# A change to a kernel

A Trainium2 kernel in raw Bass. Each change is traced through the code before it is run; then its result is given, and at the end why.

## The inputs

From the reference program:

~~~python
D_MODEL = 1024
BATCH = 1
SEQ = 512
DEPTH = 1
DEC_BATCH = 8
DEC_SEQ = 1
PAST_LEN = 4096
PAGE_SIZE = 128
N_META = 16
RWKV_WIDTH = D_MODEL // 2
RWKV_HEAD_DIM = 64
RWKV_HEADS = RWKV_WIDTH // RWKV_HEAD_DIM
DECAY_LORA = 64
AAA_LORA = 64
GATE_LORA = 128
SHIFT_WIDTH = 3 * RWKV_WIDTH + DECAY_LORA + AAA_LORA + GATE_LORA
LNX_EPS = 64e-5
RET_WIDTH = D_MODEL // 2
RET_HEADS = 4
RET_KEY_DIM = RET_WIDTH // RET_HEADS
RET_VAL_DIM = RET_WIDTH // RET_HEADS
RET_CHUNK = 128
ROPE_BASE = 10000.0
IN_WIDTH = SHIFT_WIDTH + 4 * RET_WIDTH + 2 * D_MODEL
N_GROUPS = 4
EXPERTS_PER_GROUP = 4
N_EXPERTS = N_GROUPS * EXPERTS_PER_GROUP
TOP_K = 2
EXPERT_FF = 256
RMS_EPS = 1e-6
kernel_name = "rwkv7_retention_hier_moe_step"
F32 = jnp.float32
_drawn_inputs = setup_inputs
def setup_inputs(seed: int = 0) -> dict:
    key = jax.random.key(seed)
    ks = jax.random.split(key, 40)
    n = lambda i, shape, s: jax.random.normal(ks[i], shape, F32) * s
    L = DEPTH
    return {
        'x_prompt': n(0, (BATCH, SEQ, D_MODEL), 1.0),
        'x_sample': n(1, (DEC_BATCH, DEC_SEQ, D_MODEL), 1.0),
        'state_wkv': n(2, (L, DEC_BATCH, RWKV_HEADS, RWKV_HEAD_DIM, RWKV_HEAD_DIM), 1.0),
        'state_shift': n(3, (L, DEC_BATCH, SHIFT_WIDTH), 1.0),
        'state_ret': n(4, (L, DEC_BATCH, RET_HEADS, RET_KEY_DIM, RET_VAL_DIM), 0.5),
        'meta_tokens': n(5, (N_META, D_MODEL), 1.0),
        'norm1_g': 1.0 + n(6, (L, D_MODEL), 0.05),
        'w_in': n(7, (L, D_MODEL, IN_WIDTH), D_MODEL ** -0.5),
        'shift_mu': jax.random.uniform(ks[8], (L, SHIFT_WIDTH), F32),
        'decay_w0': jax.random.uniform(ks[9], (L, RWKV_WIDTH), F32, -6.0, 1.0),
        'decay_up': n(10, (L, DECAY_LORA, RWKV_WIDTH), 0.1),
        'aaa_a0': n(11, (L, RWKV_WIDTH), 0.1),
        'aaa_up': n(12, (L, AAA_LORA, RWKV_WIDTH), 0.5 * AAA_LORA ** -0.5),
        'gate_up': n(13, (L, GATE_LORA, RWKV_WIDTH), GATE_LORA ** -0.5),
        'k_k': 0.85 + n(14, (L, RWKV_WIDTH), 0.05),
        'k_a': 1.0 + n(15, (L, RWKV_WIDTH), 0.05),
        'r_k': n(16, (L, RWKV_HEADS, RWKV_HEAD_DIM), 0.1),
        'lnx_w': 1.0 + n(17, (L, RWKV_WIDTH), 0.05),
        'lnx_b': n(18, (L, RWKV_WIDTH), 0.01),
        'w_branch_a': n(19, (L, RWKV_WIDTH, D_MODEL), RWKV_WIDTH ** -0.5),
        'w_branch_b': n(20, (L, RET_WIDTH, D_MODEL), RET_WIDTH ** -0.5),
        'w_out': n(21, (L, D_MODEL, D_MODEL), D_MODEL ** -0.5),
        'norm2_g': 1.0 + n(22, (L, D_MODEL), 0.05),
        'router_group_w': n(23, (L, D_MODEL, N_GROUPS), D_MODEL ** -0.5),
        'router_group_b': n(24, (L, N_GROUPS), 0.01),
        'router_expert_w': n(25, (L, D_MODEL, N_EXPERTS), D_MODEL ** -0.5),
        'router_expert_b': n(26, (L, N_EXPERTS), 0.01),
        'expert_w_gate': n(27, (L, N_EXPERTS, D_MODEL, EXPERT_FF), D_MODEL ** -0.5),
        'expert_w_up': n(28, (L, N_EXPERTS, D_MODEL, EXPERT_FF), D_MODEL ** -0.5),
        'expert_w_down': n(29, (L, N_EXPERTS, EXPERT_FF, D_MODEL), EXPERT_FF ** -0.5),
        'final_norm_g': 1.0 + n(30, (D_MODEL,), 0.05),
    }
def setup_inputs(seed=0):
    import zlib
    import numpy as np
    out = dict(_drawn_inputs(seed))
    spreads = {}
    factors = {'lnx_b': 5.41, 'router_group_b': 7.312, 'router_expert_b': 8.0}
    for name, (base, spread) in spreads.items():
        noise = np.random.default_rng([zlib.crc32(name.encode()), seed]).standard_normal(out[name].shape)
        drawn = base * np.exp(spread * noise) if base else spread * noise
        out[name] = jnp.asarray(drawn.astype(out[name].dtype))
    for name, factor in factors.items():
        out[name] = (out[name] * factor).astype(out[name].dtype)
    return out
~~~

## The kernel

This version passes the check below. Parts that the changes do not touch are left out, as marked.

~~~python
import math
from contextlib import ExitStack
import numpy as np
import concourse.bass as bass
from concourse import mybir
F32 = mybir.dt.float32
I32 = mybir.dt.int32
BF16 = mybir.dt.bfloat16
ALU = mybir.AluOpType
ACT = mybir.ActivationFunctionType
AX = mybir.AxisListType
P = 128
D = 1024
KD = D // P
META, SEQ, NB = 16, 512, 8
TP = META + SEQ
T = TP + NB
HT = T // 2
PAST = 4096
NP = 4
RH = 4
C = 64
CHUNKS = [(c * C, min(C, TP - c * C)) for c in range((TP + C - 1) // C)]
LEVELS = [1, 2, 4, 8, 16, 32]
DECAY = math.exp(-0.5)
EPS = 1e-6
LNX_EPS = 64e-5
NE, NG, EPG, FF = 16, 4, 4, 256
SLOTS = P
TT = (T + P - 1) // P
LASTT = T - (TT - 1) * P
ROUNDS = (T + SLOTS - 1) // SLOTS
ROWS = NE * SLOTS
SHIFT_TILES = 14
RET0, GA0, GB0 = 14, 30, 38
VEC = {}
# ... lines 37 to 41 left out
NVEC = _n
CON = {}
# ... lines 44 to 50 left out
NCON = _n
NKEEP = CON["perm"][0]
def constants():
    t = np.zeros((P, NCON), np.float32)
    def put(name, a):
        o, w = CON[name]
        a = np.asarray(a, np.float32).reshape(a.shape[0], -1)
        t[:a.shape[0], o:o + w] = a
# ... lines 59 to 80 left out
    def half(b, r, c):
        return (r // (2 * b) == c // (2 * b)) & (r // b % 2 == 1) & (c // b % 2 == 0)
# ... lines 83 to 94 left out
    put("expert", np.broadcast_to(np.arange(NE), (P, NE)))
    return t
GAMMA = [float(1.0 - 2.0 ** (-5.0 - h)) for h in range(RH)]
RB = []
for _h in range(RH):
    for _r in range(2):
        _js = [j for j in range(TT) if j * P < (_r + 1) * (TP // 2)]
        for _j in _js:
            _i0 = max(_r * (TP // 2), _j * P)
            RB.append((_h, _r, _j, _i0, (_r + 1) * (TP // 2), _j == _js[0], _j == _js[-1]))
PARTS = {"j_proj": 4, "j_bb": 2}
def order():
    s = [("j_norm", 0, 0), ("j_norm", 0, 1)]
    def proj(m):
        return [("j_proj", m, 0), ("j_proj", m, 1)]
    for j in range(12):
        s += proj(RET0 + j)
        if 1 <= j <= 8:
            s += [("j_rope", j - 1, 0), ("j_rope", j - 1, 1)]
    s += [("j_vt", t) for t in range(TT)] + [("j_kt", t) for t in range(TT)]
    for h in range(RH):
        s += [("rs_v", h), ("j_proj", RET0 + 12 + h, 0), ("rs_a", h), ("j_proj", RET0 + 12 + h, 1), ("rs_b", h)]
    s += [("j_ros", h) for h in range(RH)] + [("j_rst", h) for h in range(RH)]
    for n in range(len(RB)):
        s.append(("j_score", n))
        if n:
            s.append(("att", n - 1))
    s += [("att", len(RB) - 1)] + [("osq", h) for h in range(RH)] + [("phase2",)]
    for n, m in enumerate([12, 13, 4, 5, 6, 7, 0, 1, 2, 3, 8, 9, 10, 11]):
        s += proj(m)
        if n < RH:
            s += [("j_orms", n, 0), ("j_orms", n, 1)]
# ... lines 127 to 139 left out
    def parts(st, n):
        return [("pre", st, i) for i in range(n - 1)] + [st]
    for m in range(8):
        for st in proj(GB0 + m):
            fill += parts(st, PARTS["j_proj"])
        for hf in range(2):
            fill += parts(("j_bb", m, hf), PARTS["j_bb"])
    for m in range(8):
        for st in proj(GA0 + m):
            fill += parts(st, PARTS["j_proj"])
    small = []
    budget = [0]
    def take(n=1):
        out = []
        for _ in range(n):
            if fill:
                out.append(fill.pop(0))
            if small and budget[0] and (not fill or fill[0][0] == "pre" and fill[0][2] == 0):
                out.append(small.pop(0))
                budget[0] -= 1
        return out
    def whole():
        out = []
        while fill and not (fill[0][0] == "pre" and fill[0][2] == 0):
            out += take()
        return out
# ... lines 166 to 170 left out
    for c, (_, w) in enumerate(CHUNKS):
# ... lines 172 to 206 left out
STEPS = order()
JOBS = {s: n for n, s in enumerate([s for s in STEPS if s[0].startswith("j_")])}
KINDS = {"j_proj": "in", "j_bb": "bb"}
WTILES = []
# ... lines 211 to 213 left out
WIDX = {(k, m, h): n for n, (k, m, hs) in enumerate(WTILES) for h in hs}
NW = 3
def bank_of(step):
    return JOBS[step] % 2
def hybrid_step(nc, I, O):
    with ExitStack() as ctx:
        E = ctx.enter_context
        sem_names = set()
        def sem(name):
            assert name not in sem_names
            sem_names.add(name)
            return E(nc.semaphore(name))
        NARENA = 52020
        arena = E(nc.sbuf_tensor("arena", [P, NARENA], F32))
        top = [0]
        def at(n, *dims, start=None):
            if start is None:
                start = top[0]
                top[0] += n
            assert start + n <= NARENA, (start, n)
            a = arena[:, start:start + n]
            if len(dims) == 2:
                return a.rearrange("p (a b) -> p a b", a=dims[0])
            if len(dims) == 3:
                return a.rearrange("p (a b c) -> p a b c", a=dims[0], b=dims[1])
            if len(dims) == 4:
                return a.rearrange("p (a b c d) -> p a b c d", a=dims[0], b=dims[1], c=dims[2])
            return a
        con = at(NKEEP)
        vec = at(NVEC)
        up_wa = at(512)
        up_g = at(512)
# ... lines 246 to 250 left out
        base = top[0]
        con1 = at(NCON - NKEEP)
        ret = at(16 * T, 16, T)
        v_tok = at(TT * 512, TT, RH, P)
# ... lines 255 to 292 left out
        stp = at(NP * C, NP, C)
        w_ba = at(KD * NP * P, KD, NP, P, start=raw0)
        ws = at(2048, NP, NB, 64)
        t1 = at(512, NB, 64)
        t2 = at(512, NB, 64)
        wsmp = at(NP * NB, NP, NB)
        mg0 = top[0]
        merged = at(KD * T, KD, T)
        sga = at(KD * T, KD, T)
        sh = at(SHIFT_TILES * 9, SHIFT_TILES, 9)
        eps = at(1)
        lnx_eps = at(1)
        shs = at(SHIFT_TILES * NB, SHIFT_TILES, NB)
        shd = at(SHIFT_TILES * NB, SHIFT_TILES, NB)
        def cc(name, *dims, rows=P):
            o, w = CON[name]
            a = con[0:rows, o:o + w] if o < NKEEP else con1[0:rows, o - NKEEP:o - NKEEP + w]
            if len(dims) == 2:
                return a.rearrange("p (a b) -> p a b", a=dims[0])
            if len(dims) == 3:
                return a.rearrange("p (a b c) -> p a b c", a=dims[0], b=dims[1])
            return a
        def vv(name, i):
            o = VEC[name] + i
            return vec[:, o:o + 1]
        ident, bones, ones, perm = cc("ident"), cc("bones"), cc("ones"), cc("perm")
        psum = E(nc.psum_tensor("psum", [P, 4096], F32))
        def bank(b, n=512, rows=P):
            return psum[0:rows, 512 * b:512 * b + n]
        s_load = sem("s_load")
        s_load2 = sem("s_load2")
        s_x = [sem(f"s_xin{i}") for i in range(KD // 2)]
        s_w = [sem(f"s_w{i}") for i in range(NW)]
        s_job = sem("s_job")
        s_free = [sem(f"s_free{i}") for i in range(2)]
        s_act = sem("s_act")
        s_dve = sem("s_dve")
        s_pool = sem("s_pool")
        s_sq = sem("s_sq")
        s_rms = sem("s_rms")
        s_u = sem("s_u")
        s_raw = sem("s_raw")
        s_shift = sem("s_shift")
        s_sig = sem("s_sig")
        s_kq = sem("s_kq")
        s_vb = sem("s_vb")
        s_rsp = sem("s_rsp")
        s_sn = sem("s_sn")
        s_roq = sem("s_roq")
        s_od = sem("s_od")
        s_osq = sem("s_osq")
        s_on = sem("s_on")
        s_ys = sem("s_ys")
        s_ph = sem("s_ph")
        s_smr = sem("s_smr")
        s_ws = sem("s_ws")
# ... lines 349 to 351 left out
        s_lin = sem("s_lin")
        s_kkt = sem("s_kkt")
        s_kks = sem("s_kks")
        s_kkd = sem("s_kkd")
# ... lines 356 to 388 left out
        def job(step):
            return JOBS[step]
        def job_done(eng, step):
            eng.wait_ge(s_job, JOBS[step] + 1)
        def job_read(eng, step):
            n = JOBS[step]
            eng.wait_ge(s_free[n % 2], n // 2 + 1)
        def job_ps(step, n=HT, rows=P):
            return bank(JOBS[step] % 2, n, rows)
        def cols(hf):
            return slice(hf * HT, (hf + 1) * HT)
        NCH = len(CHUNKS)
        NLEV = [sum(1 for b in LEVELS[1:] if b < w) for _, w in CHUNKS]
        LEV0 = [sum(NLEV[:c]) for c in range(NCH)]
        def wk(c, s):
            t0, w = CHUNKS[c]
            return t0, w, slice(64 * s, 64 * s + 64), slice(64 * s, 64 * s + w)
        def bc(a, n):
            return a.unsqueeze(len(a.shape)).broadcast_to(list(a.shape) + [n])
        def pairs(a):
            return a.unsqueeze(1).broadcast_to([a.shape[0], NP] + list(a.shape[1:]))
        NWE = 4
# ... lines 411 to 430 left out
        NYG = 4
# ... lines 432 to 437 left out
        NS = TT * (1 + NG)
# ... lines 439 to 457 left out
        oneb = E(nc.sbuf_tensor("oneb", [P, P], BF16))
        trib = E(nc.sbuf_tensor("trib", [P, P], BF16))
        selb = E(nc.sbuf_tensor("selb", [P, TT, NE], BF16))
        toke = E(nc.sbuf_tensor("toke", [P, 2, 2, TT, NE], BF16))
        onehot = E(nc.sbuf_tensor("onehot", [P, 2 * TT, SLOTS], BF16))
        d_i = E(nc.sbuf_tensor("d_i", [P, 2, TT], I32))
        c_w = E(nc.sbuf_tensor("c_w", [P, 2, TT], F32))
        place = E(nc.sbuf_tensor("place", [P, 2, TT], F32))
        d_f = E(nc.sbuf_tensor("d_f", [P, 2, TT], F32))
        in_r = E(nc.sbuf_tensor("in_r", [P, 2, TT], F32))
        cw_r = E(nc.sbuf_tensor("cw_r", [P, 2, TT], F32))
        dcl = E(nc.sbuf_tensor("dcl", [P, 2, TT], F32))
        n_rounds = E(nc.sbuf_tensor("n_rounds", [P, 1], I32))
        ids = E(nc.sbuf_tensor("ids", [P, NE], I32))
        eps2 = E(nc.sbuf_tensor("eps2", [P, 1], F32))
        fs = E(nc.sbuf_tensor("fs", [P, 2 * TT], F32))
        u2_dram = nc.dram_tensor("u2_rows", [T, D], F32, kind="Internal").ap()
        y_dram = nc.dram_tensor("y_rows", [ROWS, D], F32, kind="Internal").ap()
# ... lines 476 to 496 left out
        def rows_of(t):
            return LASTT if t == TT - 1 else P
        def u2_rows(t):
            return (yo if t // 2 == 1 else u2b)[0:rows_of(t), t % 2, :]
        def load_expert(eng, e):
            eng.dma_start(we[e % NWE][:, 0:4096], I["w_gu"][e]).then_inc(s_we[e % NWE], 16)
            eng.dma_start(we[e % NWE][:, 4096:6144], I["w_dn"][e]).then_inc(s_we[e % NWE], 16)
# ... lines 504 to 545 left out
            run(v.tensor_reduce(sm[:, TT:NS], ex[:, TT:NS, :], AX.X, ALU.add))
            run(v.reciprocal(sm, sm))
            tt(gw, ga, bc(sm[:, 0:TT], 4))
            tt(ex[:, TT:NS, :], ex[:, TT:NS, :], bc(sm[:, TT:NS], 4))
            tt(wts.rearrange("p t (g e) -> p (t g) e", g=NG), ex[:, TT:NS, :],
               bc(gw.rearrange("p t g -> p (t g)"), 4))
            tt(tq, ff, wts.unsqueeze(1).broadcast_to([P, 2, TT, NE]))
            run(v.tensor_reduce(c_w[:, :, :], tq, AX.X, ALU.add))
        mixer = nc.Block()
        block = mixer.__enter__()
        @block.sync
        def _(sp):
            for k in range(0, KD, 2):
                sp.dma_start(u[:, k:k + 2, :], I["x"][:, k:k + 2, :]).then_inc(s_x[k // 2], 16)
            sp.dma_start(con, I["con"][:, 0:NKEEP]).then_inc(s_load, 16)
            sp.dma_start(vec, I["vec"]).then_inc(s_load, 16)
            def tables():
                for dst, src in ((con1, I["con"][:, NKEEP:NCON]), (shs, I["sh0"]), (up_wa, I["up_wa"]),
                                 (up_g, I["up_g"])):
                    sp.dma_start(dst, src).then_inc(s_load2, 16)
            def weights(i):
                kind, m, _ = WTILES[i]
                if i >= NW:
                    k0, m0, h0 = WTILES[i - NW]
                    job_done(sp, (k0, m0, h0[-1]))
                nk = KD if kind == "j_proj" else NP
                sp.dma_start(wt[:, i % NW, 0:nk, :], I["w_" + KINDS[kind]][m]).then_inc(s_w[i % NW], 16)
            for i in range(len(WTILES)):
                if i == 1:
                    tables()
                if i == NW:
                    sp.dma_start(s_new, I["rets0"]).then_inc(s_rets, 16)
                if i == 16 + NW:
                    sp.wait_ge(s_sn, RH)
                    sp.wait_ge(s_roq, RH)
                    sp.dma_start(O["rets"], s_new).then_inc(s_out, 16)
                    for h in range(RH):
                        job_read(sp, ("j_rst", h))
                    sp.dma_start(O["retp"], ret_st).then_inc(s_out, 16)
                if i == 16 + 8:
                    sp.wait_ge(s_ph, 1)
                    sp.dma_start(ws, I["wkv0"]).then_inc(s_sld, 16)
                weights(i)
            sp.wait_ge(s_st, NCH + 1)
            sp.wait_ge(s_ps, 2 * NCH)
            sp.dma_start(w_ba, I["w_ba"].rearrange("m p k c -> p m k c")).then_inc(s_ba, 16)
            sp.dma_start(O["wkvp"], st[:, NCH % 2]).then_inc(s_out, 16)
            sp.wait_ge(s_raw, SHIFT_TILES)
            sp.dma_start(O["shift"], sh).then_inc(s_out, 16)
            sp.wait_ge(s_ws, NP)
            sp.dma_start(O["wkvs"], ws).then_inc(s_out, 16)
            sp.wait_ge(s_ys, NP)
            for i in range(2):
                m = slice(4 * i, 4 * i + 4)
                sp.dma_start(w_out[:, m], I["w_out"][m].rearrange("m p k c -> p m k c")).then_inc(s_wo[i], 16)
                if i == 0:
                    for q in range(2):
                        job_done(sp, ("j_proj", GA0 + 7, q))
                    sp.dma_start(u, I["x"]).then_inc(s_xr, 16)
                    for dst, src in ((wr, I["w_r"]), (bias, I["b_r"])):
                        sp.dma_start(dst, src).then_inc(d_ld, 16)
            sp.wait_ge(s_out, 16 * 5)
            for hf in range(2):
                job_read(sp, ("j_ba", 7, hf))
            sp.dma_start(g_row, I["gfrow"]).then_inc(d_ld, 16)
            for e in range(2):
                load_expert(sp, e)
            for q in range(2):
                job_done(sp, ("j_out", 6 + q, 1))
            for e in range(2, NWE):
                load_expert(sp, e)
        @block.tensor
        def _(pe):
            mm = nc.tensor.matmul
            def open_job(step):
                n = JOBS[step]
                if n >= 2:
                    pe.wait_ge(s_free[n % 2], n // 2)
                return job_ps(step)
            def products(step, nk, rhs, part=None):
                kind, m, hf = step
                np_ = PARTS.get(kind)
                ps = job_ps(step) if part else open_job(step)
                i = WIDX[step]
                if hf == WTILES[i][2][0] and not part:
                    pe.wait_ge(s_w[i % NW], 16 * (i // NW + 1))
                for k in range(nk) if part is None else range(part * nk // np_, (part + 1) * nk // np_):
                    if step == ("j_proj", RET0, 0):
                        pe.wait_ge(s_u, k + 1)
                    if step == ("j_proj", RET0, 1) and k == 0:
                        pe.wait_ge(s_u, 2 * KD)
                    last = mm(ps, wt[:, i % NW, k, :], rhs[:, k, cols(hf)], start=(k == 0), stop=(k == nk - 1))
                if part is None or part == np_ - 1:
                    last.then_inc(s_job, 1)
            pe.wait_ge(s_load, 32)
            halved = [s_[1] for s_ in STEPS if s_[0] == "pre"]
            for step in STEPS:
                kind = step[0]
                if kind == "j_norm":
                    ps = open_job(step)
                    for k in range(KD):
                        if step[2] == 0:
                            pe.wait_ge(s_sq, k + 1)
                        last = mm(ps, ones, merged[:, k, cols(step[2])], start=(k == 0), stop=(k == KD - 1))
                    last.then_inc(s_job, 1)
                elif kind == "j_proj":
                    products(step, KD, u, PARTS[kind] - 1 if step in halved else None)
                elif kind == "pre":
                    if step[1] == ("j_bb", 0, 0):
                        pe.wait_ge(s_on, RH)
                    _, whole_step, part = step
                    products(whole_step, *((KD, u) if whole_step[0] == "j_proj" else (NP, ret_o)), part)
                elif kind == "j_rope":
                    _, j, hf = step
                    if j == 0:
                        pe.wait_ge(s_load2, 64)
                    job_read(pe, ("j_proj", RET0 + j, hf))
                    ps = open_job(step)
                    mm(ps, perm, ret[:, j, cols(hf)], start=True, stop=True).then_inc(s_job, 1)
                elif kind in ("j_vt", "j_kt"):
# ... lines 666 to 669 left out
                    if kind == "j_vt":
                        job_read(pe, ("j_proj", RET0 + 11, 0))
                        job_read(pe, ("j_proj", RET0 + 11, 1))
                    else:
                        pe.wait_ge(s_kq, 16)
                    for h in range(RH):
                        src = ret[:, (8 if kind == "j_vt" else 4) + h, t * P:t * P + n]
                        last = nc.tensor.transpose(ps[:, h * P:(h + 1) * P], src, ident)
                    last.then_inc(s_job, 1)
                elif kind == "rs_a":
                    h = step[1]
                    pe.wait_ge(s_vb, h + 1)
                    if h:
                        pe.wait_ge(s_sn, h)
                    job_read(pe, ("j_kt", TT - 1))
                    for q in range(2):
# ... lines 686 to 688 left out
                elif kind == "rs_b":
                    h = step[1]
                    pe.wait_ge(s_sn, h + 1)
                    if h:
                        pe.wait_ge(s_od, h)
                    for q in range(2):
                        last = mm(bank(6 + q, 512, NB), ret[:, h, TP:T], s_new[:, h, 4 * q:4 * q + 4, :],
                                  start=True, stop=True)
                    last.then_inc(s_roq, 1)
                elif kind == "j_ros":
                    h = step[1]
                    open_job(step)
                    pe.wait_ge(s_od, h + 1)
                    mm(job_ps(step, NB), o_smp[0:NB, h, :], ident[0:NB, 0:NB], start=True,
                       stop=True).then_inc(s_job, 1)
# ... lines 704 to 709 left out
                elif kind == "att":
# ... lines 711 to 713 left out
                    g = 2 * h + r
                    if first and g >= 2:
                        pe.wait_ge(s_atf[g % 2], g // 2)
                    job_read(pe, ("j_score", b))
# ... lines 718 to 729 left out
                elif kind == "j_orms":
                    ps = open_job(step)
                    pe.wait_ge(s_osq, step[1] + 1)
                    mm(ps, ones, tmp[:, step[1], cols(step[2])], start=True, stop=True).then_inc(s_job, 1)
                elif kind == "j_lora":
# ... lines 735 to 741 left out
                elif kind in ("j_kkn", "j_bon"):
                    _, p, hf = step
                    ps = open_job(step)
                    pe.wait_ge(s_kkt if kind == "j_kkn" else s_bont, p + 1)
                    mm(ps, bones, tmp[:, p, cols(hf)],
                       start=True, stop=True).then_inc(s_job, 1)
# ... lines 748 to 875 left out
                elif kind in ("j_ba", "j_out"):
                    _, m, hf = step
                    w, nk, x = (w_ba, NP, ly) if kind == "j_ba" else (w_out, KD, merged)
                    ps = open_job(step)
                    if kind == "j_ba":
# ... lines 881 to 888 left out
                elif kind == "tok":
                    _, g, k = step
                    if k == 0 and g == 0:
                        pe.wait_ge(d_wr, 1)
                    if k == 0 and g:
                        pe.wait_ge(d_xc, 2)
                    job_read(pe, ("j_out", k, g))
# ... lines 896 to 924 left out
        SHIFT_ORDER = [s_[1] for s_ in STEPS if s_[0] == "j_proj" and s_[1] < SHIFT_TILES and s_[2] == 0]
        def shifted(m):
            return [r_f, k_f, v_f][m // 4][:, m % 4, :] if m < 12 else (wad, gd)[m - 12]
        @block.scalar
        def _(act):
            own = [0]
            def run(ins, s=None):
                if s is None:
                    own[0] += 1
                    ins.then_inc(s_act, 1)
                    act.wait_ge(s_act, own[0])
                else:
                    ins.then_inc(s, 1)
            def f(out, in_, fn=ACT.Copy, s=None, **kw):
                run(nc.scalar.activation(out, in_, fn, **kw), s)
            act.wait_ge(s_load, 32)
            for step in STEPS:
                kind = step[0]
                free = s_free[JOBS[step] % 2] if step in JOBS else None
                if kind == "j_norm":
                    job_done(act, step)
                    f(tmp[:, 0, cols(step[2])], job_ps(step), ACT.Sqrt, scale=1.0 / D, bias=eps, s=free)
                elif kind == "j_proj":
                    _, m, hf = step
                    job_done(act, step)
                    if m < SHIFT_TILES:
                        i = SHIFT_ORDER.index(m)
                        if i == 0:
                            act.wait_ge(s_ph, 1)
                        if i >= 2:
                            act.wait_ge(s_shift, i - 1)
                        f(raw[:, i % 2, 1 + hf * HT:1 + (hf + 1) * HT], job_ps(step), s=free)
                        if hf:
                            job_read(act, ("j_proj", m, 0))
                            job_read(act, step)
                            f(sh[:, m, :], raw[:, i % 2, TP:TP + 9], s=s_raw)
                    elif m < RET0 + 12:
                        f(ret[:, m - RET0, cols(hf)], job_ps(step), s=free)
                    elif m < GA0:
                        f(ret[:, m - RET0, cols(hf)], job_ps(step), ACT.Sigmoid, s=s_sig)
                    elif m < GB0:
                        f(sga[:, m - GA0, cols(hf)], job_ps(step), ACT.Sigmoid, s=free)
                    else:
                        f(merged[:, m - GB0, cols(hf)], job_ps(step), ACT.Sigmoid, s=free)
                elif kind == "j_vt":
                    t = step[1]
# ... lines 971 to 986 left out
                elif kind == "j_orms":
                    _, h, hf = step
                    job_done(act, step)
                    f(tmp[:, h, cols(hf)], job_ps(step), ACT.Sqrt, scale=1.0 / P, bias=eps, s=free)
                elif kind == "lora_in":
                    act.wait_ge(s_load2, 64)
                    act.wait_ge(s_shift, 2)
                    f(wad[0:64, :], wad[0:64, :], ACT.Tanh, s=s_lin)
                    f(gd, gd, ACT.Sigmoid, s=s_lin)
# ... lines 996 to 1003 left out
                elif kind == "j_kkn":
                    job_done(act, step)
                    f(tmp[:, step[1], cols(step[2])], job_ps(step), ACT.Sqrt, s=free)
                elif kind == "wk_prep":
                    c = step[1]
# ... lines 1009 to 1047 left out
                elif kind == "j_var":
                    _, p, hf = step
                    job_done(act, step)
                    f(tmp[:, p, cols(hf)], job_ps(step), ACT.Sqrt, scale=1.0 / 64, bias=lnx_eps, s=free)
                elif kind == "x2":
                    act.wait_ge(s_out, 16 * 5)
# ... lines 1054 to 1060 left out
                    for t in range(2):
                        f(junk, x2t[:, t, :], ACT.Square, accum_out=ssq[:, t:t + 1], s=d_ss)
                        act.wait_ge(d_ss, t + 1)
                    f(rstd[:, 0:2], ssq[:, 0:2], ACT.Sqrt, scale=1.0 / D, bias=eps2[:, :], s=d_rt)
                    act.wait_ge(d_rc, 1)
                    for t in range(2):
                        f(u2_rows(t), x2t[:, t, :], ACT.Copy, scale=rstd[:, t:t + 1], s=d_u2)
                elif kind == "route":
# ... lines 1069 to 1071 left out
                    for t in range(2, TT):
                        act.wait_ge(d_x, 2 if t < TT - 1 else 3)
                        n = rows_of(t)
                        f(junk[0:n], src[t - 2], ACT.Square, accum_out=ssq[0:n, t:t + 1], s=d_ss)
                        act.wait_ge(d_ss, t + 1)
                    f(rstd[:, 2:TT], ssq[:, 2:TT], ACT.Sqrt, scale=1.0 / D, bias=eps2[:, :], s=d_rt)
                    for t in range(2, TT):
                        n = rows_of(t)
# ... lines 1080 to 1087 left out
                        f(u2_rows(t), x2t[0:n, t, :], ACT.Copy, scale=rstd[0:n, t:t + 1], s=d_u2)
        @block.vector
        def _(dve):
            v = nc.vector
            own = [0]
            counts = {}
            def run(ins, s=None):
                s = s_dve if s is None else s
                counts[s.name] = counts.get(s.name, 0) + 1
                ins.then_inc(s, 1)
                if s.name in alone:
                    dve.wait_ge(s, counts[s.name])
            alone = {x.name for x in (s_dve, s_sq, s_u, s_shift, s_kq, s_vb, s_sn, s_od, s_osq, s_ph, s_kkt,
                                      s_bont, s_ab, s_abp, s_tri, s_tt, s_st, s_smt, s_ws, s_on, s_xl, s_ys, s_vsd, s_ya,
                                      s_mg, d_wr, d_rc, d_ll, d_sel, d_n)}
            def tt(out, a, b, op=ALU.mult, s=None):
                run(v.tensor_tensor(out, a, b, op), s)
            def stt(out, a, sc_, b, op0, op1, s=None):
                run(v.scalar_tensor_tensor(out, a, sc_, b, op0, op1), s)
            def ts(out, a, s1, s2, op0, op1=None, s=None):
                run(v.tensor_scalar(out, a, s1, s2, op0, op1) if op1 is not None
                    else v.tensor_scalar(out, a, s1, None, op0), s)
            def decayed(c):
                _, w, _, _ = wk(c, 0)
                q = c % 2
                for i in range(2):
                    tt(bkp[:, i, :, 0:w], bk[:, q, i, :, 0:w], bc(ep[:, q, :, w], w), s=s_abp if i else None)
            dve.wait_ge(s_load, 32)
            run(v.memset(eps, EPS))
            run(v.memset(lnx_eps, LNX_EPS))
            for k in range(KD):
                dve.wait_ge(s_x[k // 2], 16)
                tt(merged[:, k, :], u[:, k, :], u[:, k, :], s=s_sq)
            nsig = 0
            for step in STEPS:
                kind = step[0]
                free = s_free[JOBS[step] % 2] if step in JOBS else None
                if kind == "j_norm":
                    hf = step[2]
                    job_read(dve, step)
                    run(v.reciprocal(tmp[:, 1, cols(hf)], tmp[:, 0, cols(hf)]))
                    for k in range(KD):
                        x = u[:, k, cols(hf)]
                        stt(x, x, vv("norm1_g", k), tmp[:, 1, cols(hf)], ALU.mult, ALU.mult, s=s_u)
                elif kind == "j_proj":
                    _, m, hf = step
                    if m < SHIFT_TILES and hf:
                        i = SHIFT_ORDER.index(m)
                        x = raw[:, i % 2, :]
                        o = shifted(m)
                        dve.wait_ge(s_raw, i + 1)
                        tt(dif[:, 0:TP], x[:, 0:TP], x[:, 1:TP + 1], ALU.subtract)
                        tt(shd[:, m, :], shs[:, m, :], sh[:, m, 1:9], ALU.subtract)
                        stt(o[:, TP:T], shd[:, m, :], vv("mu", m), sh[:, m, 1:9], ALU.mult, ALU.add)
                        stt(o[:, 0:TP], dif[:, 0:TP], vv("mu", m), x[:, 1:TP + 1], ALU.mult, ALU.add, s=s_shift)
                    elif RET0 + 12 <= m < GA0:
                        nsig += 1
                        dve.wait_ge(s_sig, nsig)
                        tt(ret[:, m - RET0, cols(hf)], job_ps(step), ret[:, m - RET0, cols(hf)], s=free)
                elif kind == "j_rope":
                    _, j, hf = step
# ... lines 1149 to 1154 left out
                    job_read(dve, step)
                    tt(x, tmp[:, 2, 0:HT], tmp[:, 3, 0:HT], ALU.add, s=s_kq)
                elif kind == "j_kt":
                    t = step[1]
# ... lines 1159 to 1164 left out
                elif kind == "rs_v":
# ... lines 1166 to 1171 left out
                    tt(vb[0:LASTT], v_tok[0:LASTT, TT - 1, h, :].unsqueeze(1).broadcast_to([LASTT, NB, P]),
                       bc(cc("smask", rows=LASTT), P), s=s_vb)
                elif kind == "rs_a":
                    h = step[1]
                    dve.wait_ge(s_rsp, h + 1)
                    stt(s_new[:, h].rearrange("p b v -> p (b v)"), s_new[:, h].rearrange("p b v -> p (b v)"),
                        GAMMA[h], psum[:, 2048:3072], ALU.mult, ALU.add, s=s_sn)
                elif kind == "rs_b":
                    h = step[1]
# ... lines 1181 to 1183 left out
                    run(v.tensor_reduce(o_smp[0:NB, h, :], o_diag[0:NB].rearrange("p b v -> p v b"), AX.X, ALU.add),
                        s_od)
                elif kind == "j_score":
                    n_ = step[1]
# ... lines 1188 to 1306 left out
                    def tok_bc(a):
                        return bc(a[:, p, TP:T], 64)
# ... lines 1309 to 1379 left out
        def _(pool):
            for t in range(TT):
                pool.wait_ge(d_u2, t + 1)
                pool.dma_start(u2_dram[t * P:t * P + rows_of(t), :], u2_rows(t))\
                    .then_inc(d_u2w[t % 2], 16)
            pool.wait_ge(d_u2w[0], 16 * 3)
            pool.wait_ge(d_u2w[1], 16 * 2)
# ... lines 1387 to 1412 left out
        with nc.Fori(0, rounds) as r:
            def at_least(eng, s, per, n):
                assert n > 0
                eng.wait_ge(s, r * per + n)
            with nc.Block() as block:
                @block.sync
                def _(sp):
                    for e in range(NWE, NE):
                        at_least(sp, q_dn, NE, e - NWE + 1)
                        load_expert(sp, e)
                    for t in range(TT):
                        at_least(sp, z_y, TT, t + 1)
                        sp.nop(nofuse=True)
                        n = rows_of(t)
                        sp.dma_start(O["y"][t * P:t * P + n, :], yo[0:n, t % 2, :]).then_inc(z_out[t % 2], 16)
                    at_least(sp, z_out[0], 48, 48)
                    at_least(sp, z_out[1], 32, 32)
                    sp.nop(nofuse=True)
                    with sp.If(r + 1 < rounds):
                        for e in range(NWE):
                            load_expert(sp, e)
                @block.gpsimd
                def _(pool):
                    def then(s, per, n):
                        at_least(pool, s, per, n)
                        pool.nop(nofuse=True)
                    then(q_id, 1, 1)
                    for e in range(NE):
                        if e >= 2:
                            then(q_tr, NE, e - 1)
                        pool.indirect_dma_start(ug[:, e % 2, :], None, u2_dram,
                                                bass.IndirectOffsetOnAxis(ap=ids[:, e:e + 1], axis=0))\
                            .then_inc(q_g[e % 2], 16)
                    then(q_ix, 1, 1)
                    for i in range(2):
                        then(q_yd[i], 8 * 16, 8 * 16)
                    for j in range(2 * TT):
                        t, i = j // 2, j % 2
                        n = rows_of(t)
                        if j >= NYG:
                            then(q_cb, 2 * TT, j - NYG + 1)
                        pool.indirect_dma_start(yg[0:n, j % NYG, :], None, y_dram,
                                                bass.IndirectOffsetOnAxis(ap=d_i[0:n, i, t:t + 1], axis=0))\
                            .then_inc(q_yg[j % NYG], 16)
                @block.tensor
                def _(pe):
                    mm = nc.tensor.matmul
                    def to_channels(e):
                        at_least(pe, q_g[e % 2], 8 * 16, 16 * (e // 2 + 1))
                        if e:
                            at_least(pe, q_ue, NE, e)
                        for k in range(KD):
                            last = nc.tensor.transpose(psum[:, P * k:P * (k + 1)], ug[:, e % 2, P * k:P * (k + 1)], ident)
                        last.then_inc(q_tr, 1)
                    for j in range(2 * TT):
                        at_least(pe, q_oh, 2 * TT, j + 1)
                        for part in range(2):
                            last = mm(bank(5, NE), onehot[:, j, :], toke[:, part, j % 2, j // 2, :],
                                      start=(j + part == 0), stop=(j == 2 * TT - 1 and part == 1))
                    last.then_inc(q_pid, 1)
                    to_channels(0)
                    for i in range(NE + 1):
                        if i < NE:
                            at_least(pe, q_ue, NE, i + 1)
                            at_least(pe, s_we[i % NWE], 4 * 32, 32 * (i // NWE + 1))
                            if i >= 2:
                                at_least(pe, q_h, NE, i - 1)
                            for k in range(KD):
                                last = mm(bank(2 + i % 2), ue[:, i % 2, k, :], w_gu[i % NWE][:, k, :], start=(k == 0),
                                          stop=(k == KD - 1))
                            last.then_inc(q_gu, 1)
                        if i:
                            e = i - 1
                            at_least(pe, q_h, NE, e + 1)
                            if e:
                                at_least(pe, q_hte, NE, e)
                            for f in range(2):
                                last = nc.tensor.transpose(bank(4)[:, P * f:P * f + P], hh[:, P * f:P * f + P], ident)
                            last.then_inc(q_ht, 1)
                        if i + 1 < NE:
                            to_channels(i + 1)
                        if i:
                            e = i - 1
                            at_least(pe, q_hte, NE, e + 1)
                            if e:
                                at_least(pe, q_yo, NE, e)
                            for f in range(2):
                                for q in range(2):
                                    last = mm(bank(6 + q), hht[:, f, :], w_dn[e % NWE][:, f, 512 * q:512 * q + 512],
                                              start=(f == 0), stop=(f == 1))
                            last.then_inc(q_dn, 1)
                @block.scalar
                def _(act):
                    a = nc.scalar.activation
                    for i in range(NE + 1):
                        if i < NE:
                            at_least(act, q_gu, NE, i + 1)
                            if i:
                                at_least(act, q_h, NE, i)
                            a(sig, bank(2 + i % 2, FF), ACT.Sigmoid).then_inc(q_sig, 1)
                        if i:
                            at_least(act, q_ht, NE, i)
                            a(hht.rearrange("p f t -> p (f t)"), bank(4, 256), ACT.Copy).then_inc(q_hte, 1)
                        if i:
                            e = i - 1
                            at_least(act, q_dn, NE, e + 1)
                            if e >= 2:
                                at_least(act, q_yd[e % 2], 8 * 16, 16 * (e // 2))
                            a(yo[:, e % 2, :], psum[:, 3072:4096], ACT.Copy).then_inc(q_yo, 1)
                            at_least(act, q_yo, NE, e + 1)
                            act.dma_start(y_view[:, e, :], yo[:, e % 2, :]).then_inc(q_yd[e % 2], 16)
                    for t in range(TT):
                        n = rows_of(t)
                        at_least(act, q_cb, 2 * TT, 2 * t + 2)
                        if t:
                            at_least(act, z_ss, TT, t)
                        a(junk[0:n], x2t[0:n, t, :], ACT.Square, accum_out=fs[0:n, t:t + 1]).then_inc(z_ss, 1)
                        at_least(act, z_ss, TT, t + 1)
                        a(fs[0:n, TT + t:TT + t + 1], fs[0:n, t:t + 1], ACT.Sqrt, scale=1.0 / D,
                          bias=eps2[0:n, :]).then_inc(z_rt, 1)
# ... lines 1533 to 1535 left out
                    def tt(out, x, y, op, s):
                        v.tensor_tensor(out, x, y, op).then_inc(s, 1)
# ... lines 1538 to 1557 left out
                    def rows_in(e):
                        at_least(dve, q_tr, NE, e + 1)
                        tt(ue[:, e % 2], psum[:, 0:1024].rearrange("p (k t) -> p k t", k=KD),
                           bc(vec[:, o2:o2 + KD], P), ALU.mult, q_ue)
# ... lines 1562 to 1605 left out
    vec = np.concatenate([x[n][0].reshape(-1, P) for n in ("norm1_g", "shift_mu", "decay_w0", "aaa_a0", "k_k", "k_a", "r_k", "lnx_w", "lnx_b", "norm2_g")], 0)
# ... lines 1607 to 1610 left out
    def tiles(w):
        return c(w.reshape(w.shape[0] // P, P, w.shape[1] // P, P).transpose(2, 1, 0, 3))
# ... lines 1613 to 1625 left out
def host_outputs(o):
    r = {}
    r["wkvp"] = o["wkvp"].reshape(2, 64, 4, 64).transpose(2, 0, 3, 1).reshape(1, 1, 8, 64, 64)
    r["wkvs"] = o["wkvs"].reshape(2, 64, 4, 8, 64).transpose(3, 2, 0, 4, 1).reshape(1, 8, 8, 64, 64)
    sh = o["shift"].transpose(2, 1, 0).reshape(9, 14 * P)
    r["shiftp"], r["shifts"] = sh[0].reshape(1, 1, -1), sh[1:].reshape(1, 8, -1)
    r["retp"] = o["retp"].transpose(1, 0, 2)[None, None]
    r["rets"] = o["rets"].transpose(2, 1, 0, 3)[None]
    return r
OUTS = {"y": (T, D), "wkvp": (P, NP, 64), "shift": (P, SHIFT_TILES, 9), "retp": (P, RH, P),
        "wkvs": (P, NP, NB, 64), "rets": (P, RH, NB, P)}
def kernel(**inputs):
    import concourse.bacc as bacc
    from concourse.bass_utils import run_bass_kernel_spmd
    nc = bacc.Bacc("TRN2", target_bir_lowering=False, num_devices=1)
    arrays = host_inputs({n: np.asarray(a) for n, a in inputs.items()})
    ins = {n: nc.dram_tensor(f"in_{n}", a.shape, F32, kind="ExternalInput").ap() for n, a in arrays.items()}
    outs = {n: nc.dram_tensor(f"out_{n}", s, F32, kind="ExternalOutput").ap() for n, s in OUTS.items()}
    hybrid_step(nc, ins, outs)
    r = run_bass_kernel_spmd(nc, [{f"in_{n}": a for n, a in arrays.items()}], core_ids=[0]).results[0]
    o = host_outputs({n: r[f"out_{n}"] for n in OUTS})
    y = r["out_y"]
    return (y[None, META:TP], y[TP:T, None], o["wkvp"], o["shiftp"], o["retp"], o["wkvs"], o["shifts"], o["rets"])
~~~

## The check

Each version is built for the chip and then run in the instruction-level simulator with its race detector on. The run must end, and the outputs must be finite and agree with the reference within bounds. A version can fail by a data race, a semaphore race, a deadlock, NaN or inf, wrong values, a read of memory that it has not written, or a refusal by the build. The simulator fills memory that was never written with NaN and refuses most reads of bytes that still belong to an earlier tile. The race detector takes semaphore waits and drains, with what follows from them, as order. Queue order serves between TensorE's matmuls and transposes, except in the row-tile case below; on another engine it does not order a compute instruction's write after an earlier compute instruction's read, whatever the distance. It also counts as data races, when nothing orders them, two engines on one PSUM bank and 32-partition quadrant, reads included; two matmuls from different row tiles of one tiling mode into one bank and quadrant; and two Pool instructions in which different Q7 cores both read or both write the same 16 partitions, the cores being counted from each operand's start partition. A wait on an engine's compute instruction covers its earlier compute instructions. Most reads of SBUF or PSUM bytes last written under another tensor's name are refused, padding included.

## Change 1, to the kernel above

~~~diff
--- before.py
+++ after.py
@@ -104,11 +104,13 @@
             RB.append((_h, _r, _j, _i0, (_r + 1) * (TP // 2), _j == _js[0], _j == _js[-1]))
 PARTS = {"j_proj": 4, "j_bb": 2}
 def order():
-    s = [("j_norm", 0, 0), ("j_norm", 0, 1)]
     def proj(m):
         return [("j_proj", m, 0), ("j_proj", m, 1)]
+    s = [("sq", 0), ("j_norm", 0, 0), ("sq", 1), ("j_proj", RET0, 0), ("j_norm", 0, 1), ("j_proj", RET0 + 1, 0),
+         ("j_proj", RET0, 1), ("j_proj", RET0 + 1, 1)]
     for j in range(12):
-        s += proj(RET0 + j)
+        if j > 1:
+            s += proj(RET0 + j)
         if 1 <= j <= 8:
             s += [("j_rope", j - 1, 0), ("j_rope", j - 1, 1)]
     s += [("j_vt", t) for t in range(TT)] + [("j_kt", t) for t in range(TT)]
@@ -302,6 +304,7 @@
         sh = at(SHIFT_TILES * 9, SHIFT_TILES, 9)
         eps = at(1)
         lnx_eps = at(1)
+        dummy = at(1)
         shs = at(SHIFT_TILES * NB, SHIFT_TILES, NB)
         shd = at(SHIFT_TILES * NB, SHIFT_TILES, NB)
         def cc(name, *dims, rows=P):
@@ -321,7 +324,7 @@
             return psum[0:rows, 512 * b:512 * b + n]
         s_load = sem("s_load")
         s_load2 = sem("s_load2")
-        s_x = [sem(f"s_xin{i}") for i in range(KD // 2)]
+        s_x = [[sem(f"s_xin{hf}_{i}") for i in range(KD // 2)] for hf in range(2)]
         s_w = [sem(f"s_w{i}") for i in range(NW)]
         s_job = sem("s_job")
         s_free = [sem(f"s_free{i}") for i in range(2)]
@@ -329,6 +332,9 @@
         s_dve = sem("s_dve")
         s_pool = sem("s_pool")
         s_sq = sem("s_sq")
+        s_sqa = sem("s_sqa")
+        s_eps = sem("s_eps")
+        s_dum = sem("s_dum")
         s_rms = sem("s_rms")
         s_u = sem("s_u")
         s_raw = sem("s_raw")
@@ -555,10 +561,12 @@
         block = mixer.__enter__()
         @block.sync
         def _(sp):
-            for k in range(0, KD, 2):
-                sp.dma_start(u[:, k:k + 2, :], I["x"][:, k:k + 2, :]).then_inc(s_x[k // 2], 16)
-            sp.dma_start(con, I["con"][:, 0:NKEEP]).then_inc(s_load, 16)
-            sp.dma_start(vec, I["vec"]).then_inc(s_load, 16)
+            for hf in range(2):
+                for k in range(0, KD, 2):
+                    sp.dma_start(u[:, k:k + 2, cols(hf)], I["x"][:, k:k + 2, cols(hf)]).then_inc(s_x[hf][k // 2], 16)
+                if hf == 0:
+                    sp.dma_start(con, I["con"][:, 0:NKEEP]).then_inc(s_load, 16)
+                    sp.dma_start(vec, I["vec"]).then_inc(s_load, 16)
             def tables():
                 for dst, src in ((con1, I["con"][:, NKEEP:NCON]), (shs, I["sh0"]), (up_wa, I["up_wa"]),
                                  (up_g, I["up_g"])):
@@ -632,8 +640,8 @@
                 for k in range(nk) if part is None else range(part * nk // np_, (part + 1) * nk // np_):
                     if step == ("j_proj", RET0, 0):
                         pe.wait_ge(s_u, k + 1)
-                    if step == ("j_proj", RET0, 1) and k == 0:
-                        pe.wait_ge(s_u, 2 * KD)
+                    if step == ("j_proj", RET0, 1):
+                        pe.wait_ge(s_u, KD + k + 1)
                     last = mm(ps, wt[:, i % NW, k, :], rhs[:, k, cols(hf)], start=(k == 0), stop=(k == nk - 1))
                 if part is None or part == np_ - 1:
                     last.then_inc(s_job, 1)
@@ -644,8 +652,7 @@
                 if kind == "j_norm":
                     ps = open_job(step)
                     for k in range(KD):
-                        if step[2] == 0:
-                            pe.wait_ge(s_sq, k + 1)
+                        pe.wait_ge(s_sq if k % 2 == 0 else s_sqa, KD // 2 * step[2] + k // 2 + 1)
                         last = mm(ps, ones, merged[:, k, cols(step[2])], start=(k == 0), stop=(k == KD - 1))
                     last.then_inc(s_job, 1)
                 elif kind == "j_proj":
@@ -937,11 +944,18 @@
                     ins.then_inc(s, 1)
             def f(out, in_, fn=ACT.Copy, s=None, **kw):
                 run(nc.scalar.activation(out, in_, fn, **kw), s)
-            act.wait_ge(s_load, 32)
+            act.wait_ge(s_eps, 1)
+            f(dummy, eps, ACT.Sqrt, s=s_dum)
             for step in STEPS:
                 kind = step[0]
                 free = s_free[JOBS[step] % 2] if step in JOBS else None
+                if kind == "sq":
+                    for k in range(1, KD, 2):
+                        act.wait_ge(s_x[step[1]][k // 2], 16)
+                        f(merged[:, k, cols(step[1])], u[:, k, cols(step[1])], ACT.Square, s=s_sqa)
                 if kind == "j_norm":
+                    if step[2] == 0:
+                        act.wait_ge(s_load, 32)
                     job_done(act, step)
                     f(tmp[:, 0, cols(step[2])], job_ps(step), ACT.Sqrt, scale=1.0 / D, bias=eps, s=free)
                 elif kind == "j_proj":
@@ -1097,7 +1111,7 @@
                 ins.then_inc(s, 1)
                 if s.name in alone:
                     dve.wait_ge(s, counts[s.name])
-            alone = {x.name for x in (s_dve, s_sq, s_u, s_shift, s_kq, s_vb, s_sn, s_od, s_osq, s_ph, s_kkt,
+            alone = {x.name for x in (s_dve, s_sq, s_eps, s_u, s_shift, s_kq, s_vb, s_sn, s_od, s_osq, s_ph, s_kkt,
                                       s_bont, s_ab, s_abp, s_tri, s_tt, s_st, s_smt, s_ws, s_on, s_xl, s_ys, s_vsd, s_ya,
                                       s_mg, d_wr, d_rc, d_ll, d_sel, d_n)}
             def tt(out, a, b, op=ALU.mult, s=None):
@@ -1112,18 +1126,21 @@
                 q = c % 2
                 for i in range(2):
                     tt(bkp[:, i, :, 0:w], bk[:, q, i, :, 0:w], bc(ep[:, q, :, w], w), s=s_abp if i else None)
-            dve.wait_ge(s_load, 32)
-            run(v.memset(eps, EPS))
+            run(v.memset(eps, EPS), s_eps)
             run(v.memset(lnx_eps, LNX_EPS))
-            for k in range(KD):
-                dve.wait_ge(s_x[k // 2], 16)
-                tt(merged[:, k, :], u[:, k, :], u[:, k, :], s=s_sq)
             nsig = 0
             for step in STEPS:
                 kind = step[0]
                 free = s_free[JOBS[step] % 2] if step in JOBS else None
-                if kind == "j_norm":
+                if kind == "sq":
+                    for k in range(0, KD, 2):
+                        dve.wait_ge(s_x[step[1]][k // 2], 16)
+                        x = u[:, k, cols(step[1])]
+                        tt(merged[:, k, cols(step[1])], x, x, s=s_sq)
+                elif kind == "j_norm":
                     hf = step[2]
+                    if hf == 0:
+                        dve.wait_ge(s_load, 32)
                     job_read(dve, step)
                     run(v.reciprocal(tmp[:, 1, cols(hf)], tmp[:, 0, cols(hf)]))
                     for k in range(KD):
~~~

### Trace

1. Hunks in order.
 - `order()`: adds ("sq",0) and ("sq",1); the first jobs become norm0, RET0/0, norm1, RET0+1/0, RET0/1, RET0+1/1; the j loop skips projections for j = 0, 1.
 - Arena: `dummy`, one float.
 - Semaphores: `s_x` becomes 2 by 4; `s_sqa`, `s_eps` and `s_dum` are new.
 - SP: x is loaded in halves of 268 columns; con and vec go between the halves.
 - PE: `s_u` waits for RET0/1 go per k; norm waits alternate `s_sq` and `s_sqa` for both halves.
 - ACT: start wait moves from `s_load` to `s_eps`; dummy Sqrt; odd-k squares; `s_load` wait at norm0.
 - DVE: `s_eps` joins `alone`; the start wait on `s_load` goes; full-width squares become even-k half squares; `s_load` wait at norm0.

2. Job numbers. norm0 = 0 (bank 0), RET0/0 = 1 (bank 1), norm1 = 2 (bank 0), RET0+1/0 = 3 (bank 1), RET0/1 = 4 (bank 0), RET0+1/1 = 5 (bank 1). `open_job` for job 2 waits `s_free[0]` >= 1, met by ACT's Sqrt of norm0. Job 3 waits `s_free[1]` >= 1, ACT's copy of RET0/0. Job 4 waits `s_free[0]` >= 2, the Sqrt of norm1; job 5 waits `s_free[1]` >= 2. All six releases are ACT's, in step order. There were six jobs before rope 0 earlier too, so later parities do not move. "sq" does not begin with "j_", so it takes no job, and `free` is guarded by `if step in JOBS`.

3. Square counts. DVE increments `s_sq` for k = 0, 2, 4, 6: 1 to 4 in half 0, 5 to 8 in half 1. ACT increments `s_sqa` likewise for k = 1, 3, 5, 7. PE waits for `KD // 2 * step[2] + k // 2 + 1`. Half 0: k = 0 gives s_sq 1, k = 1 gives s_sqa 1, k = 7 gives s_sqa 4. Half 1: k = 0 gives 5, k = 4 gives 7, k = 7 gives s_sqa 8. Each value names exactly the square that is read. Each semaphore has one incrementing engine; the Trainium skill states that ScalarE and VectorE queues are strict FIFO, so the values climb in issue order.

4. Could a square read x before its DMA landed? DMA k writes planes k and k+1 of one half and adds 16 to `s_x[hf][k // 2]`. DVE k = 6 waits index 3; ACT k = 7 waits index 3; the first trips wait index 0. One DMA per semaphore, so 16 means everything landed. cols(0) is 0:268 and cols(1) is 268:536, together T = 536.

5. Can DVE overwrite u while ACT still squares it? norm0's `stt(x, x, ...)` writes u[:, k, half 0] for all k, odd ones included. DVE first runs `job_read(dve, step)`, s_free[0] >= 1, signalled by ACT's Sqrt, which follows ACT's four squares in program order. That wait covers ACT's earlier instructions, and PE could finish norm0 only after `s_sqa` reached 4. For half 1, s_free[0] >= 2 plays the same part. The odd planes DVE did not square itself share the DMA semaphores that it did wait on.

6. Half crossings. During norm0's multiply, half 1 of u may still be arriving: disjoint columns. DVE and ACT write merged half 1 while PE may read merged half 0, also disjoint. tmp[:, 0] and tmp[:, 1] are split by `cols` in the same way.

7. `s_u`. norm0 gives 1 to 8, norm1 gives 9 to 16. RET0/0 waits k+1. RET0+1/0 follows on PE with no wait of its own, reading half 0 only, after PE has already seen 8. RET0/1 waits 9 at k = 0, 13 at k = 4, 16 at k = 7. RET0+1/1 and everything later come after 16.

8. Deadlock? Follow the chain. ACT: sq0, norm0, sq1, RET0/0, norm1. DVE: sq0, norm0, sq1, norm1. PE: norm0, RET0/0, norm1, RET0+1/0. PE RET0/0 needs DVE norm0, which needs ACT norm0, which needs PE norm0. ACT's sq1 needs only DMA, and SP issues those before any waiting weight tile. PE norm1 needs DVE sq1 and ACT sq1; the former sits after DVE norm0, which is already satisfied. ACT norm1 needs PE norm1; DVE norm1 needs ACT norm1. RET0+1/0 needs only half 0. No edge returns.

9. Weight tiles. The construction of WTILES is partly left out. If a tile covers both halves, tile 0 is RET0 and tile 1 is RET0+1; slot 0 is refilled by tile 3 after `job_done` of RET0/1, slot 1 after RET0+1/1, and RET0+2 comes later still. If only adjacent halves share a tile, there are four tiles; tile 3 waits for RET0/0, and PE's first-half test waits each tile's own `s_w`. Then `i == 16 + NW` would fall at tile 19 with 18 retention tiles, still after all tiles that `s_sn` and `s_roq` need. Neither form stalls.

10. Removed waits. DVE's start `s_load` guarded vec; its first use is `vv("norm1_g", k)` in norm0, now behind `dve.wait_ge(s_load, 32)`. ACT waits it at norm0, PE still at its top. The memsets and squares touch neither con nor vec. DVE drops no other wait.

11. eps and dummy. DVE writes eps with `s_eps`; ACT waits 1, then reads it as the dummy's input and later as bias. `lnx_eps` is memset with its own completion wait before the squares that ACT's norm0 depends on through PE. `dummy` is written and never read; `s_dum` has no waiter. Sqrt and Square are legal ScalarE functions on SBUF fp32.

12. Does an early `ret` write strike live data? ACT now writes ret[:, 0, half 0] while merged half 1 and u half 1 are live. merged is allocated without `start`, and ret is too; likely distinct ranges. The placements of u and tmp are left out; rope already uses tmp beside ret, and projections read u while ret is written.

13. Space and others. One float joins an arena of 52020 whose total cannot be formed, as many `at` lines are left out; the assert is an open but small risk. Seven more semaphores are added against the 256 on the core, of which some are reserved; the kernel's total is also unseen. "sq" falls through PE's printed chain, as other engine-specific kinds do. Rope 0 still follows all four first projections.

14. Weighing: no printed line yields a fault. The riskiest new access is DVE's in-place scaling of odd u planes that ACT squares; `job_read(dve, step)` closes it. A pass is forecast, with residual doubt over arena room and unseen lines.

Verdict before the run: it passes the check (chance of passing: 88 in 100).

### Result

The version passed the check.

## Why change 1 passed

A near version failed with a semaphore race:

~~~text
SemaphoreRace: DVE (I-4921) waits for semaphore $102 s_xin0 >= 16, which can be met by SP (I-52) (incremented it to 16) and also by SP (I-58) (incremented it to 32): on hardware the wait may pass after either.
~~~

From that version to this one:

~~~diff
--- before.py
+++ after.py
@@ -325,5 +325,5 @@
         s_load = sem("s_load")
         s_load2 = sem("s_load2")
-        s_x = [sem(f"s_xin{i}") for i in range(KD // 2)]
+        s_x = [[sem(f"s_xin{hf}_{i}") for i in range(KD // 2)] for hf in range(2)]
         s_w = [sem(f"s_w{i}") for i in range(NW)]
         s_job = sem("s_job")
@@ -564,5 +564,5 @@
             for hf in range(2):
                 for k in range(0, KD, 2):
-                    sp.dma_start(u[:, k:k + 2, cols(hf)], I["x"][:, k:k + 2, cols(hf)]).then_inc(s_x[k // 2], 16)
+                    sp.dma_start(u[:, k:k + 2, cols(hf)], I["x"][:, k:k + 2, cols(hf)]).then_inc(s_x[hf][k // 2], 16)
                 if hf == 0:
                     sp.dma_start(con, I["con"][:, 0:NKEEP]).then_inc(s_load, 16)
@@ -952,7 +952,9 @@
                 if kind == "sq":
                     for k in range(1, KD, 2):
-                        act.wait_ge(s_x[k // 2], 16 * (step[1] + 1))
+                        act.wait_ge(s_x[step[1]][k // 2], 16)
                         f(merged[:, k, cols(step[1])], u[:, k, cols(step[1])], ACT.Square, s=s_sqa)
                 if kind == "j_norm":
+                    if step[2] == 0:
+                        act.wait_ge(s_load, 32)
                     job_done(act, step)
                     f(tmp[:, 0, cols(step[2])], job_ps(step), ACT.Sqrt, scale=1.0 / D, bias=eps, s=free)
@@ -1133,5 +1135,5 @@
                 if kind == "sq":
                     for k in range(0, KD, 2):
-                        dve.wait_ge(s_x[k // 2], 16 * (step[1] + 1))
+                        dve.wait_ge(s_x[step[1]][k // 2], 16)
                         x = u[:, k, cols(step[1])]
                         tt(merged[:, k, cols(step[1])], x, x, s=s_sq)
~~~

The change splits each x load into two halves, and DVE and ACT may start squaring half 0 while half 1 is still in flight. The easiest break is the semaphore that announces the data.

In the near version, both halves of a plane pair incremented one `s_x[k // 2]`, and the waits read `16 * (step[1] + 1)`. The message shows the consequence: DVE waits for `s_xin0 >= 16`, which "can be met by SP (I-52)" and also by SP (I-58), since nothing orders the second DMA after that wait or after the first DMA's increments.

The rule comes from the message, and the Trainium skill's DMA page gives the reason: a DMA's 16 increments arrive from up to 16 engines that finish independently. Early completions of a second DMA on the same semaphore can therefore fill the count before the first has landed.

The passing version declares `s_x` as 2 by 4 semaphores, increments `s_x[hf][k // 2]`, and waits 16 on `s_x[step[1]][k // 2]` on both engines. Each semaphore then has exactly one DMA, so 16 means that half has landed.

`s_load` still carries two DMAs, con and vec, but every printed wait on it asks for the total, 32. The later in-place scaling of odd planes is kept after ACT's squares by `job_read(dve, step)`.

On a chip. No chip run of this version is shown, and a pass in the simulator leaves that open.

The trace in hindsight. The forecast was right. Step 4 decided it: "One DMA per semaphore, so 16 means everything landed" is the property whose absence made the near version fail. Steps 3, 5, 7 and 8 close the other risks, and their counts hold on recount: squares reach 4 and then 8 on each of `s_sq` and `s_sqa`, and `s_u` reaches 8 and then 16. One sentence is false, without harm to the forecast: step 6 lets PE read merged half 0 while DVE and ACT write half 1, but both engines reach ("sq", 1) only after norm0, where ACT's `job_done` and DVE's `job_read` already wait for PE's last read of half 0.

Step 9 rested on the left-out construction of WTILES and tried two guesses; step 12 rested on unseen placements of `u` and `tmp`; step 13 left the arena total and the semaphore total open. The pass settles those doubts for the build and the simulator: the tile order does not stall, no overlap was reported, and the space and semaphores suffice.

To carry over. When one DMA load is split into several that may be in flight together, check that each partial wait has a semaphore which only that part increments, or that the wait asks for the total of all of them.
